# A change to a kernel

A Trainium2 kernel in raw Bass. Each change is traced through the code before it is run; then its result is given, and at the end why.

## The inputs

From the reference program:

~~~python
D_MODEL = 1024
BATCH = 1
SEQ = 256
DEPTH = 4
DEC_BATCH = 8
DEC_SEQ = 8
PAST_LEN = 1024
PAGE_SIZE = 128
N_HEADS = 16
HEAD_DIM = D_MODEL // N_HEADS
D_FF = 2816
RMS_EPS = 1e-6
ROPE_THETA = 10000.0
N_MIXERS = 4
LAYER_PATTERN = ('chunk_mlp', 'swa', 'short_conv', 'nsa')
CM_WIDTH = D_MODEL
CM_CHUNK = 128
CM_GROUPS = 4
SWA_KV_HEADS = 2
SWA_WINDOW = 128
SC_WIDTH = D_MODEL
SC_CONV_W = 3
NSA_KV_HEADS = 2
NSA_CMP_LEN = 32
NSA_CMP_STRIDE = 16
NSA_CMP_HIDDEN = 256
NSA_SEL_LEN = 64
NSA_SEL_TOP = 16
NSA_WINDOW = 128
NSA_Q_BLOCK_PROMPT = 64
NSA_Q_BLOCK_SAMPLE = 1
NEG_INF = -1e30
FORCE_SCORE = 1e9
kernel_name = 'hybrid_chunkmlp_swa_shortconv_nsa_decode_step'
_drawn_inputs = setup_inputs
def setup_inputs(seed: int = 0) -> dict:
    key = jax.random.key(seed)
    ks = iter(jax.random.split(key, 32))
    def nrm(shape, scale):
        return jax.random.normal(next(ks), shape, jnp.float32) * scale
    n_pages = PAST_LEN // PAGE_SIZE
    n_used = DEC_BATCH * n_pages
    n_pool = n_used + n_used // 4
    qd = N_HEADS * HEAD_DIM
    page_table = jax.random.permutation(next(ks), n_pool)[:n_used].reshape(DEC_BATCH, n_pages).astype(jnp.int32)
    return {
        'x_prompt': nrm((BATCH, SEQ, D_MODEL), 1.0),
        'x_sample': nrm((DEC_BATCH, DEC_SEQ, D_MODEL), 1.0),
        'cache_swa_kv': nrm((DEC_BATCH, SWA_WINDOW, 2, SWA_KV_HEADS, HEAD_DIM), 1.0),
        'state_conv': nrm((DEC_BATCH, SC_CONV_W - 1, SC_WIDTH), 1.0),
        'cache_nsa_kv': nrm((n_pool, PAGE_SIZE, 4, NSA_KV_HEADS, HEAD_DIM), 1.0),
        'cache_nsa_win_kv': nrm((DEC_BATCH, NSA_WINDOW, 2, NSA_KV_HEADS, HEAD_DIM), 1.0),
        'page_table': page_table,
        'norm_g': 1.0 + nrm((DEPTH, 3, D_MODEL), 0.05),
        'final_norm_g': 1.0 + nrm((D_MODEL,), 0.05),
        'ffn_in': nrm((DEPTH, 2, D_MODEL, 2 * D_FF), D_MODEL ** -0.5),
        'ffn_out': nrm((DEPTH, 2, D_FF, D_MODEL), D_FF ** -0.5),
        'cm_w_in': nrm((D_MODEL, 2 * CM_WIDTH), D_MODEL ** -0.5),
        'cm_norm_g': 1.0 + nrm((CM_WIDTH,), 0.05),
        'cm_w_s': nrm((CM_GROUPS, CM_CHUNK, CM_CHUNK), CM_CHUNK ** -0.5),
        'cm_b_s': 1.0 + nrm((CM_GROUPS, CM_CHUNK), 0.1),
        'cm_w_out': nrm((CM_WIDTH, D_MODEL), CM_WIDTH ** -0.5),
        'swa_w_qkv': nrm((D_MODEL, qd + 2 * SWA_KV_HEADS * HEAD_DIM), D_MODEL ** -0.5),
        'swa_sinks': nrm((N_HEADS,), 1.0),
        'swa_w_o': nrm((qd, D_MODEL), qd ** -0.5),
        'sc_w_in': nrm((D_MODEL, 3 * SC_WIDTH), D_MODEL ** -0.5),
        'sc_conv_w': nrm((SC_CONV_W, SC_WIDTH), SC_CONV_W ** -0.5),
        'sc_w_out': nrm((SC_WIDTH, D_MODEL), SC_WIDTH ** -0.5),
        'nsa_w_in': nrm((D_MODEL, qd + 6 * NSA_KV_HEADS * HEAD_DIM + 3 * N_HEADS), D_MODEL ** -0.5),
        'nsa_cmp_w1': nrm((2, NSA_CMP_LEN, HEAD_DIM, NSA_CMP_HIDDEN), (NSA_CMP_LEN * HEAD_DIM) ** -0.5),
        'nsa_cmp_pe': nrm((2, NSA_CMP_LEN, HEAD_DIM), 0.5),
        'nsa_cmp_w2': nrm((2, NSA_CMP_HIDDEN, HEAD_DIM), NSA_CMP_HIDDEN ** -0.5),
        'nsa_w_o': nrm((qd, D_MODEL), qd ** -0.5),
    }
def setup_inputs(seed=0):
    import zlib
    import numpy as np
    out = dict(_drawn_inputs(seed))
    spreads = {}
    factors = {}
    for name, (base, spread) in spreads.items():
        noise = np.random.default_rng([zlib.crc32(name.encode()), seed]).standard_normal(out[name].shape)
        drawn = base * np.exp(spread * noise) if base else spread * noise
        out[name] = jnp.asarray(drawn.astype(out[name].dtype))
    for name, factor in factors.items():
        out[name] = (out[name] * factor).astype(out[name].dtype)
    return out
~~~

## The kernel

This version passes the check below. Parts that the changes do not touch are left out, as marked.

~~~python
from contextlib import ExitStack
import numpy as np
import concourse.bass as bass
from concourse import mybir
F32 = mybir.dt.float32
F32R = mybir.dt.float32r
I32 = mybir.dt.int32
ACT = mybir.ActivationFunctionType
ALU = mybir.AluOpType
AX = mybir.AxisListType
P = 128
D = 1024
KT = D // P
NP_TOK = 256
NS_TOK = 64
T = NP_TOK + NS_TOK
NB, NQ = 8, 8
FF = 2816
FT = FF // P
CW = 256
EPS = 1e-6
HD = 64
SCALE = HD ** -0.5
PAST = 1024
# ... lines 25 to 30 stand in the diff
N_CMP_P = 15
N_CMP_S = 63
PRIME = 4
def const_tables():
    c = {}
# ... lines 36 to 46 left out
    pos = np.concatenate([np.arange(NP_TOK), np.tile(PAST + np.arange(NQ), NB)]).astype(np.float32)
    ang = (pos[None, :] * inv[:, None]).astype(np.float32)
    c["cos"] = np.tile(np.cos(ang), (4, 1)).astype(np.float32)
    c["sin"] = np.tile(np.sin(ang), (4, 1)).astype(np.float32)
    i = np.arange(P)[:, None]
# ... lines 52 to 58 stand in the diff
    c["m_new"] = np.concatenate([np.where((k // NQ == b) & (k % NQ <= s), 0.0, NEG) for b in range(NB)], 1)
    ok = 16 * (np.arange(40)[None, :] - 8) + 31 <= i
    c["m_cmp"] = np.where(ok, 0.0, NEG)
    c["ok_cmp"] = np.where(ok, 1.0, 0.0)
    c["sum_r"] = ((i // 64 == j // 64) & (i % NQ == j % NQ)).astype(np.float32)
    c["bd"] = (i // 64 == j // 64).astype(np.float32)
# ... lines 65 to 82 left out
def program(nc, A, O, schedule):
    ctx = ExitStack()
    with ctx:
# ... lines 86 to 113 left out
        GATE_AT = top[0]
# ... lines 115 to 117 left out
        UP_AT = top[0]
        up = sb("up", [P, 2, T])
        HIN_AT = top[0]
# ... lines 121 to 134 left out
        bank = [ctx.enter_context(nc.psum_tensor(f"bank{i}", [P, 512], F32)) for i in range(8)]
# ... lines 136 to 156 left out
        gate_silu_space, up_space, h_space = Space(GATE_AT, UP_AT), Space(UP_AT, HIN_AT), Space(HIN_AT, HIN_AT + 2 * T * 4)
        def cst(name):
            a, n = COLS[name]
            return const[:, a:a + n]
# ... lines 161 to 229 left out
        def dve_split(dve, n, i=0, step=0, k=KT):
            one = n in narrow and not step
            for half in range(1 if one else 2):
                s = (2 * n + half) % HALVES
                dve.wait_ge(hi_ready, 2 * n + half + 1 + 2 * step * i)
                dve.tensor_tensor(w_lo[:, s, 0:k, :], raw[:, n % RAW, 0:k, P * half:P * half + P],
                                  w_hi[:, s, 0:k, :].bitcast(F32), ALU.subtract).then_inc(lo_ready, 2 if one else 1)
# ... lines 237 to 251 left out
        def pe_norm(pe, norm):
# ... lines 253 to 255 left out
            pe.matmul(bank[4][:, 0:T], cst("ones"), ssum[:, :], start=True, stop=True).then_inc(stat_ready, 1)
# ... lines 257 to 286 left out
        def act_std(act, norm):
# ... lines 288 to 290 left out
            act.activation(std[:, :], bank[4][:, 0:T], ACT.Sqrt, bias=cst("eps"), scale=1.0 / D).then_inc(std_ready, 1)
        def act_x_hi(act, norm, m):
            act.activation(x_hi[:, bass.ds(m, 1), :], x[:, bass.ds(m, 1), :], ACT.Copy,
                           scale=gains[:, norm, bass.ds(m, 1)]).then_inc(xhi_ready, 1)
        def act_ffn_in(act, st):
# ... lines 296 to 298 left out
            with act.Fori(0, FT // 2) as i:
# ... lines 300 to 305 left out
                for f in range(2):
                    act.wait_ge(prod_ready, base + f + 3 + 2 * i)
                    act.activation(h_hi[:, bass.ds(2 * i + f, 1), :], h[:, f:f + 1, :], ACT.Copy).then_inc(hhi_ready, 1)
# ... lines 309 to 331 left out
        def dve_x_lo(dve, norm, m):
            dve.scalar_tensor_tensor(out=x_lo[:, bass.ds(m, 1), :], in0=x[:, bass.ds(m, 1), :],
                                     scalar=gains[:, norm, bass.ds(m, 1)], in1=x_hi[:, bass.ds(m, 1), :].bitcast(F32),
                                     op0=ALU.mult, op1=ALU.subtract).then_inc(xlo_ready, 1)
        def dve_take(dve, n, g, dst, i=0, step=0, gstep=0):
            dve.wait_ge(half_used, 2 * n + g % 2 + 1 + 2 * step * i)
            dve.tensor_tensor(dst, bank[g % BANKS][:, 0:T], rstd[:, :], ALU.mult).then_inc(evacuated, 1)
# ... lines 339 to 351 left out
        def dve_add_x(dve, n, g, m, scale, i=0, step=0):
            dve.wait_ge(half_used, 2 * n + g % 2 + 1 + 2 * step * i)
            xm = x[:, bass.ds(m, 1), :]
            dve.scalar_tensor_tensor(out=xm, in0=bank[g % BANKS][:, 0:T].rearrange("p (a t) -> p a t", a=1),
                                     scalar=scale, in1=xm, op0=ALU.mult, op1=ALU.add).then_inc(evacuated, 1)
# ... lines 357 to 383 left out
        def pool_square(pool, norm, m):
            pool.wait_ge(ssum_step, 17 * norm + 1 + 2 * m)
            pool.tensor_tensor(sq[:, :].rearrange("p (a t) -> p a t", a=1), x[:, bass.ds(m, 1), :], x[:, bass.ds(m, 1), :],
                               ALU.mult).then_inc(ssum_step, 1)
            pool.wait_ge(ssum_step, 17 * norm + 2 + 2 * m)
            pool.tensor_tensor(ssum[:, :], ssum[:, :], sq[:, :], ALU.add).then_inc(ssum_step, 1)
        def pool_ffn_in(pool, st):
            g0 = st["g0"]
            base = FT * st["ffn"]
            with pool.Fori(0, FT // 2) as i:
                for f in range(2):
# ... lines 395 to 397 left out
                    pool.tensor_tensor(h[:, f, :], silu[:, f, :], up[:, f, :], ALU.mult).then_inc(prod_ready, 1)
                for f in range(2):
# ... lines 400 to 402 left out
                    pool.tensor_tensor(h_lo[:, t, :], h[:, f:f + 1, :], h_hi[:, t, :].bitcast(F32),
                                       ALU.subtract).then_inc(hlo_ready, 1)
# ... lines 405 to 426 left out
        def pe_final(pe):
            pe.wait_ge(ssum_step, 17 * final_norm + 17)
            pe.wait_ge(std_ready, final_norm)
            pe.matmul(bank[4][:, 0:T], cst("ones"), ssum[:, :], start=True, stop=True).then_inc(stat_ready, 1)
        def dve_final(dve):
            dve_rstd(dve, final_norm)
            for m in range(KT):
                xm = x[:, m, :]
                dve.scalar_tensor_tensor(out=xm, in0=xm, scalar=gains[:, final_norm, m:m + 1], in1=rstd[:, :],
                                         op0=ALU.mult, op1=ALU.mult).then_inc(y_ready, 1)
# ... lines 437 to 474 left out
        if "cm" in kinds:
            area = Area()
# ... lines 477 to 508 left out
        def act_cm_in(act, st):
# ... lines 510 to 521 left out
            act.activation(vstd[:, :], bank[4][:, 0:T], ACT.Sqrt, bias=cst("eps"), scale=1.0 / D).then_inc(vstd_ready, 1)
# ... lines 523 to 531 left out
        def dve_cm_in(dve, st):
# ... lines 533 to 546 left out
            dve.tensor_tensor(cm_ws_s[:, :, :], cm_ws_s[:, :, :],
                              cst("tri")[0:NS_TOK, 0:NS_TOK].rearrange("p (a j) -> p a j", a=1).broadcast_to([NS_TOK, 4, NS_TOK]),
                              ALU.mult).then_inc(ws_ready, 1)
# ... lines 550 to 552 left out
            for m in range(KT):
                vm = cm_v[:, m, :]
                dve.scalar_tensor_tensor(out=vm, in0=vm, scalar=gains[:, 13, m:m + 1], in1=vrstd[:, :],
                                         op0=ALU.mult, op1=ALU.mult).then_inc(vn_ready, 1)
            for m in range(KT + 1):
                if m < KT:
# ... lines 559 to 563 left out
                    dve.tensor_tensor(y, bank[cm_banks[m % 2]][:, 0:T], cm_bs[:, m // 2, :], ALU.add).then_inc(cy_biased, 1)
                    dve.wait_ge(cy_biased, m + 1)
                    dve.tensor_tensor(y, y, cm_u[:, m, :], ALU.mult).then_inc(cy_ready, 1)
# ... lines 567 to 571 left out
        def pool_cm_in(pool, st):
            pool.wait_ge(evacuated, st["g0"])
            pool.memset(vsum[:, :], 0.0).then_inc(vsum_step, 1)
            with pool.Fori(0, KT) as m:
# ... lines 576 to 578 left out
                pool.tensor_tensor(vsq[:, :].rearrange("p (a t) -> p a t", a=1), vm, vm, ALU.mult).then_inc(vsum_step, 1)
                pool.wait_ge(vsum_step, 2 + 2 * m)
                pool.tensor_tensor(vsum[:, :], vsum[:, :], vsq[:, :], ALU.add).then_inc(vsum_step, 1)
        def pe_cm(pe, st):
            pe_in(pe, st)
            pe.wait_ge(vsum_step, 17)
            pe.matmul(bank[4][:, 0:T], cst("ones"), vsum[:, :], start=True, stop=True).then_inc(vstat_ready, 1)
# ... lines 586 to 594 left out
            pe.wait_ge(evacuated, st["g0"] + st["groups"])
# ... lines 596 to 605 left out
        if "sc" in kinds:
            area = Area()
# ... lines 608 to 669 left out
        def pool_sc_in(pool, st):
# ... lines 671 to 677 left out
            def product(m):
# ... lines 679 to 681 left out
                pool.tensor_tensor(by_sequence(sc_z[:, m, 2 + NP_TOK:], NQ + 2)[:, :, 2:NQ + 2], by_sequence(sc_c[:, f, NP_TOK:]),
                                   by_sequence(sc_h[:, f, NP_TOK:]), ALU.mult).then_inc(z_ready, 1)
            def gated(m):
# ... lines 685 to 690 left out
                pool.tensor_tensor(by_sequence(sc_y[:, f, NP_TOK:]), by_sequence(sc_b[:, m, NP_TOK:]),
                                   by_sequence(cv[:, NP_TOK + 2:], NQ + 2)[:, :, 0:NQ], ALU.mult).then_inc(sc_y_ready, 1)
            def remainder(m):
# ... lines 694 to 712 left out
        def flat1(a):
            return a.rearrange("p a n -> p (a n)")
        def turns_of(turns, c):
            return [(r, src, dst) for r, (tile, src, dst) in enumerate(turns) if tile // 2 == c]
        def pe_in_turning(pe, st, turns, between=None):
            n0, g0, norm = st["n0"], st["g0"], st["norm"]
            def turn(c):
                for r, src, _ in turns_of(turns, c):
                    pe.wait_ge(evacuated, g0 + turns[r][0] + 1)
                    pe.wait_ge(rot_sin, st["rope"] + r + 1)
                    pe.matmul(bank[5 + r % 2][:, 0:T], cst("perm"), flat1(src), start=True, stop=True).then_inc(rot_turned, 1)
# ... lines 724 to 734 left out
        def dve_in_turning(dve, st, outs, turns, between=None):
            n0, g0 = st["n0"], st["g0"]
            def turned(c):
                for r, _, dst in turns_of(turns, c):
# ... lines 739 to 741 left out
                    dve.tensor_tensor(rot_s[:, r % 2, :], bank[5 + r % 2][:, 0:T], cst("sin"), ALU.mult).then_inc(rot_sin, 1)
                    dve.wait_ge(rot_sin, at + 3)
                    dve.wait_ge(rot_cos, at + 1)
                    dve.tensor_tensor(flat1(dst), rot_c[:, r % 2, :], rot_s[:, r % 2, :], ALU.add).then_inc(rope_ready, 1)
# ... lines 746 to 755 left out
        def pool_turns(pool, st, turns):
            for r, (tile, src, _) in enumerate(turns):
# ... lines 758 to 760 left out
                pool.tensor_tensor(rot_c[:, r % 2, :], flat1(src), cst("cos"), ALU.mult).then_inc(rot_cos, 1)
        def dve_take3(dve, n, half, g, dst, i=0, step=0, gstep=0, count=1):
            dve.wait_ge(half_used, 2 * n + half + 1 + 2 * step * i)
            dve.tensor_tensor(dst, bank[g % BANKS][:, 0:T].rearrange("p (a t) -> p a t", a=1),
                              rstd[:, :].rearrange("p (a t) -> p a t", a=1), ALU.mult).then_inc(evacuated, count)
        def queries(q, t, rows, grp=None):
            return q[:, bass.ds(t, 1), rows].rearrange("p a t -> p (a t)")
# ... lines 768 to 771 left out
        def rounds(engine, order, steps):
            def run(r, k, now=True, ahead=True):
                for *when, u, names in order:
                    if ahead if when else now:
                        for name in names.split():
                            if name in steps:
                                at = r + 1 if when else r
                                steps[name](PRIME + 3 * at + u + 1, u, at, (k + 1) % 2 if when else k)
            run(-1, 1, now=False)
            with engine.Fori(0, 3) as j:
                for k in range(2):
                    run(2 * j + k, k)
            run(6, 0)
# ... lines 785 to 794 stand in the diff
        if "swa" in kinds:
            area = Area()
            at_q = area("at_q", [P, KT, T])
            at_kv = area("at_kv", [P, 2, T])
            swa_turns = [(0, at_kv[:, 0:1, :], at_kv[:, 0:1, :])]
            swa_turns += [(2 + t, at_q[:, t:t + 1, :], at_q[:, t:t + 1, :]) for t in range(KT)]
            at_vt = area("at_vt", [P, 2, P])
            at_vs = area("at_vs", [NS_TOK, P])
            at_kc = area("at_kc", [P, NB, P])
            at_vc = area("at_vc", [P, NB, P])
            at_qst = area("at_qst", [P, 3, P])
            at_vst = area("at_vst", [P, P])
            at_p = area("at_p", [P, 3, 512])
# ... lines 808 to 813 stand in the diff
            swa_landed = sem("swa_landed")
            swa_passed = sem("swa_passed")
            v_turned = sem("v_turned")
            vt_ready = sem("vt_ready")
            sink_ready = sem("sink_ready")
            q_staged = sem("q_staged")
            s_ready = sem("s_ready")
            masked = sem("masked")
            at_step = [sem(f"at_step{u}") for u in range(3)]
            vst_staged = sem("vst_staged")
            neg_ready = sem("neg_ready")
            exp_ready = sem("exp_ready")
# ... lines 826 to 836 left out
        def groups(u):
            return at_p[:, u, 0:KEYS[u]].rearrange("p (g j) -> p g j", g=2)
        def scores_at(u, grp):
            return bank[2 * u + grp][:, 0:P * (u + 1)]
        def sp_swa_load(sp):
# ... lines 842 to 844 left out
            sp.dma_start(at_sink[:, :], A["sinks"]).then_inc(swa_landed, 16)
            sp.dma_start(O["swa_passed"], A["swa_old"][:, NQ:P, :]).then_inc(swa_passed, 16)
# ... lines 847 to 849 left out
        def pe_swa(pe, st):
# ... lines 851 to 859 left out
            def scores(V, u, r, k):
                pe.wait_ge(q_staged, V)
                pe.wait_ge(masked, V - (1, 3, 2)[u])
# ... lines 863 to 884 left out
            def values(V, u, r, k):
# ... lines 886 to 900 left out
        def act_swa(act, st):
# ... lines 902 to 906 left out
            act.activation(at_vs[:, :], bank[7][0:NS_TOK, 2 * P:3 * P], ACT.Copy).then_inc(vt_ready, 1)
            for c in range(3, st["chunks"]):
                act_split(act, st["n0"] + RAW + c)
            def exps(V, u, r, k):
                act.wait_ge(neg_ready, V)
                if u < 2:
                    parts = [groups(u)[:, grp, :] for grp in range(2)]
                else:
                    parts = [at_p[:, u, 0:KEYS[u]]]
# ... lines 916 to 921 stand in the diff
                act.wait_ge(o_ready, V - 3)
                if u < 2:
                    o = act.activation(at_pt[:, u, 0:KEYS[u]], turned_bank[u][:, 0:KEYS[u]], ACT.Copy)
                else:
# ... lines 926 to 928 left out
            def outs(V, u, r, k):
                act.wait_ge(o_ready, V)
                if u < 2:
                    o = act.activation(queries(h_hi, r, slice(P * u, P * u + P)), out_bank[u][:, 0:P], ACT.Copy)
                else:
                    for grp in range(2):
                        o = act.activation(sample_rows(h_hi, grp, r), out_block(out_bank[u], grp), ACT.Copy)
# ... lines 936 to 942 stand in the diff
        def out_block(b, grp):
            return b[HD * grp:HD * grp + HD, HD * grp:HD * grp + HD].rearrange("p (t s) -> p t s", s=NQ)
        def dve_swa(dve, st):
            dve_in_turning(dve, st, [at_kv[:, t:t + 1, :] for t in range(2)] + [at_q[:, t:t + 1, :] for t in range(KT)], swa_turns)
            dve.wait_ge(swa_landed, 48)
# ... lines 948 to 991 stand in the diff
                else:
                    p = at_p[:, u, 0:KEYS[u]]
                    o = dve.tensor_scalar(p, p, at_rec[:, u, 0:1], None, ALU.mult)
                o.then_inc(p_ready, 1)
            def remainder(V, u, r, k):
                dve.wait_ge(o_hi, V)
                if u < 2:
                    rows = slice(P * u, P * u + P)
                    o = dve.tensor_tensor(queries(h_lo, r, rows), out_bank[u][:, 0:P], queries(h_hi, r, rows).bitcast(F32),
                                          ALU.subtract)
                else:
                    for grp in range(2):
# ... lines 1004 to 1021 stand in the diff
                if u == 2:
                    pool.wait_ge(swa_landed, 48)
                    pool.wait_ge(o_ready, V - 3)
                    pool.tensor_copy(at_vst[:, :], flat1(at_vc[:, bass.ds(r, 1), :])).then_inc(vst_staged, 1)
            rounds(pool, SWA_ROUND, dict(scores=stage_queries, turn=stage_values))
        N_STRIDE = 8
        HROWS = 2 * N_CMP_P + 1
        n_pages = A["pool_cmp"].shape[0]
        if "nsa" in kinds:
# ... lines 1031 to 1080 left out
            n_wv = xl("n_wv", [P, NB, P])
            n_vst = xl("n_vst", [P, P])
            n_vcst = xl("n_vcst", [64, P])
            n_qss = xl("n_qss", [P, 2, P])
            n_vs = [xl(f"n_vs{a}", [NS_TOK, P]) for a in range(2)]
# ... lines 1086 to 1091 stand in the diff
            n_pairs = w1_space("n_pairs", [P, 2, 2, NP_TOK // 2])
            n_hrow = w1_space("n_hrow", [HROWS, 2, 256])
            n_p = r3("n_p", [P, 2, 1088])
            n_ps = r3("n_ps", [P, 1344])
            n_pts = r3("n_pts", [P, 1536])
# ... lines 1097 to 1115 left out
            nmasked = sem("nmasked")
            n_step = [sem(f"n_step{a}") for a in range(3)]
# ... lines 1118 to 1126 left out
            npt_turned = sem("npt_turned")
# ... lines 1128 to 1135 left out
        def stage_pages(engine, half, b):
            if half:
                engine.wait_ge(pair_lo_ready, 4 + b + 1)
            with engine.Fori(0, NPAGES) as r:
                pg = engine.value_load(pages[0:1, bass.ds(r + NPAGES * (4 * half + b), 1)], min_val=0, max_val=n_pages - 1)
                engine.dma_start(staged_pages[b // 2][:, b % 2, bass.ds(r, 1), :],
                                 A["pool_cmp"][bass.ds(pg, 1)].rearrange("a p n -> p a n")).then_inc(staged[b], 16)
# ... lines 1143 to 1179 left out
        def pe_past(pe):
            def unit(u, then=(None, None)):
# ... lines 1182 to 1184 left out
                for ht in range(2):
                    hidden_of(pe, u, ht, bank[(2 * u + ht) % 6][:, 0:8 * N_CMP_S]).then_inc(hid_ready, 1)
# ... lines 1187 to 1195 left out
            def values(half):
# ... lines 1197 to 1245 left out
        def dve_past(dve):
# ... lines 1247 to 1252 left out
            for pp in range(16):
                for e, w in enumerate((w1_hi, w1_lo)):
                    for k in range(4):
# ... lines 1256 to 1258 left out
                        if step < 4:
                            dve.tensor_scalar(acc, src, pe_of, None, ALU.mult).then_inc(bias_step, 1)
# ... lines 1261 to 1274 left out
        def act_keep_past(act, half, kv):
            act.wait_ge(cmp_made, PRIME + 2 * half + kv + 1)
            if kv == 0:
                act.activation(kcmp_s[:, 4 * half:4 * half + 4, 0:N_CMP_S],
                               bank[6][:, 0:4 * N_CMP_S].rearrange("p (b n) -> p b n", b=4), ACT.Copy).then_inc(cmp_kept, 1)
            else:
                act.activation(vcmp_s[0:N_CMP_S, 4 * half:4 * half + 4, :],
                               bank[7][0:N_CMP_S, :].rearrange("p (b d) -> p b d", b=4), ACT.Copy).then_inc(cmp_kept, 1)
# ... lines 1283 to 1304 left out
        def sp_nsa_load(sp):
            sp.dma_start(O["win_passed"], A["win_old"][:, NQ:P, :]).then_inc(win_passed, 16)
        def sp_nsa_store(sp):
            sp.wait_ge(evacuated, nsa_st["g0"] + nsa_st["groups"])
# ... lines 1309 to 1329 left out
        def pe_nsa(pe, st):
# ... lines 1331 to 1369 left out
            def scores(V, u, r, k):
                pe.wait_ge(nq_staged, V)
                pe.wait_ge(nmasked, V - 1)
# ... lines 1373 to 1398 left out
            def turn(V, u, r, k):
# ... lines 1400 to 1402 left out
                if u < 2:
# ... lines 1404 to 1406 left out
                    pe.transpose(bank[6][0:64, 0:P], n_p[:, u, 1024:1088], ident).then_inc(npt_turned, 1)
# ... lines 1408 to 1412 left out
                tr.then_inc(npt_turned, 1)
            def values(V, u, r, k):
# ... lines 1415 to 1435 left out
        def n_groups(u, a):
            return n_p[:, u, 512 * a:512 * a + 2 * P * (u + 1)].rearrange("p (g j) -> p g j", g=2)
# ... lines 1438 to 1441 left out
        def act_nsa(act, st):
# ... lines 1443 to 1466 left out
            act.wait_ge(evacuated, st["g0"] + st["groups"])
            for a in range(2):
                act.activation(n_vt[a][:, :, :], bank[5 + a][:, 0:2 * P].rearrange("p (c n) -> p c n", c=2), ACT.Copy).then_inc(nv_ready, 1)
                act.activation(n_vs[a][:, :], bank[5 + a][0:NS_TOK, 2 * P:3 * P], ACT.Copy).then_inc(nv_ready, 1)
            def exp_of(p, u, col):
                return act.activation(p, p, ACT.Exp, bias=n_neg[:, u, col:col + 1], scale=SCALE, accum_out=n_sum[:, u, col:col + 1])
            def exps(V, u, r, k):
# ... lines 1474 to 1484 left out
            def keep(V, u, r, k):
                act.wait_ge(ns_ready, V)
                act.wait_ge(npt_turned, V - 3)
                act.activation(n_ps[:, 0:512], bank[0][:, :], ACT.Copy)
                act.activation(n_ps[:, 512:1024], bank[1][:, :], ACT.Copy).then_inc(sel_kept, 1)
            def sel_exps(V, u, r, k):
                act.wait_ge(selneg_ready, r + 1)
                exp_of(n_ps[:, 0:1088], u, 1).then_inc(selexp_ready, 1)
            def copies(V, u, r, k):
                act.wait_ge(npt_turned, V)
# ... lines 1495 to 1506 left out
                act.activation(n_pts[0:N_CMP_S, 1408:1536], bank[6][0:N_CMP_S, 3 * P:4 * P], ACT.Copy).then_inc(npt_copied, 1)
            def outs(V, u, r, k):
# ... lines 1509 to 1516 left out
        def dve_nsa(dve, st):
# ... lines 1518 to 1523 left out
            def lay():
# ... lines 1525 to 1531 left out
                dve.wait_ge(n_lay_step, 4)
                dve.tensor_reduce(n_sg[:, :, :], n_srow[:, :, :].rearrange("p k (b s) -> p b k s", s=NQ), AX.X, ALU.add)\
                    .then_inc(n_lay_step, 1)
            dve_in_turning(dve, st, [n_kv[:, t:t + 1, :] for t in range(6)] + [n_gates[:, :, :], None]
                           + [n_q[:, t:t + 1, :] for t in range(KT)], nsa_turns, between={1: pair_up, 6: lay})
# ... lines 1537 to 1578 stand in the diff
                dve.wait_ge(nexp_ready, V - PRIME)
# ... lines 1580 to 1586 stand in the diff
            def scale(V, u, r, k):
                if u == 2:
                    stepped(u, r, 11)
                    dve.wait_ge(imp_ready, r + 1)
                    for col, at, n in ((0, 1280, N_CMP_S), (2, 1088, 192), (1, 0, 1088)):
                        p = n_ps[:, at:at + n]
# ... lines 1593 to 1599 stand in the diff
                        dve.tensor_scalar(pg, pg, n_fac[:, u, col:col + 1], None, ALU.mult)
                for grp in range(2):
                    pc = n_p[:, u, 1024 + 32 * grp:1056 + 32 * grp]
                    o = dve.scalar_tensor_tensor(out=pc, in0=pc, scalar=n_fac[:, u, grp:grp + 1],
                                                 in1=cst("ok_cmp")[:, 8 - 8 * u:40 - 8 * u], op0=ALU.mult, op1=ALU.mult)
                o.then_inc(np_ready[u], 1)
            def remainder(V, u, r, k):
                dve.wait_ge(no_hi, V)
                if u < 2:
                    rows = slice(P * u, P * u + P)
                    o = dve.tensor_tensor(queries(h_lo, r, rows), bank[7][:, 0:P], queries(h_hi, r, rows).bitcast(F32), ALU.subtract)
                else:
                    for grp in range(2):
                        o = dve.tensor_tensor(sample_rows(h_lo, grp, r), out_block(bank[7], grp),
# ... lines 1614 to 1646 stand in the diff
                dve.wait_ge(no_ready, V - 3)
                dve.tensor_copy(n_vcst[0:N_CMP_S, :], one(vcmp_s[0:N_CMP_S], r))
                dve.tensor_copy(n_fac[:, u, 0:1], n_sg[:, bass.ds(r, 1), 0:1].rearrange("p a k -> p (a k)"))
                dve.wait_ge(selexp_ready, r + 1)
                dve.reciprocal(n_rec[:, u, 1:3], n_sum[:, u, 1:3]).then_inc(rec_ready, 1)
                dve.wait_ge(rec_ready, r + 1)
                dve.tensor_tensor(n_fac[:, u, 1:3], n_rec[:, u, 1:3],
                                  n_sg[:, bass.ds(r, 1), 1:3].rearrange("p a k -> p (a k)"), ALU.mult).then_inc(n_step[u], 1)
            rounds(dve, NSA_ROUND, dict(mask=mask, maxima=maxima, negate=negate, inverse=inverse, gate=gate, scale=scale,
                                        remainder=remainder, block_probs=block_probs, block_scores=block_scores,
# ... lines 1657 to 1659 left out
        def pool_nsa(pool, st):
# ... lines 1661 to 1663 left out
            pool.wait_ge(evacuated, st["g0"] + st["groups"])
            pool.wait_ge(rope_ready, 2 + st["rope"] + 10)
            def stage_queries(V, u, r, k):
                pool.wait_ge(ns_ready, V - 3)
                if u < 2:
                    rows = slice(P * u, P * u + P)
                    pool.tensor_copy(n_qst[:, u, 0, :], queries(n_q, r, rows))
                    pool.tensor_copy(n_qst[:, u, 1, :], queries(n_qr, r, rows)).then_inc(nq_staged, 1)
# ... lines 1672 to 1809 left out
def lay_out(inputs, schedule):
# ... lines 1811 to 1859 left out
    sinks = v["swa_sinks"]
    ins["sinks"] = np.concatenate([np.tile(sinks[None], (P, 1)), np.repeat(sinks, NQ)[:, None]], 1)
# ... lines 1862 to 1871 left out
    for grp in range(2):
# ... lines 1873 to 1895 left out
    return tuple(np.ascontiguousarray(a) for a in out)
# ... lines 1897 to 1906 left out
~~~

## The check

Each version is built for the chip and then run in the instruction-level simulator with its race detector on. The run must end, and the outputs must be finite and agree with the reference within bounds. A version can fail by a data race, a semaphore race, a deadlock, NaN or inf, wrong values, a read of memory that it has not written, or a refusal by the build. The simulator fills memory that was never written with NaN and refuses most reads of bytes that still belong to an earlier tile.

## Change 1, to the kernel above

~~~diff
--- before.py
+++ after.py
@@ -25,6 +25,7 @@
 PAGE = 128
 NPAGES = PAST // PAGE
 NEG = -1e30
+LOWEST = -3e38
 RAW = 2
 HALVES = 2 * RAW
 BANKS = 4
@@ -52,7 +53,7 @@
     j = np.arange(P)[None, :]
     causal = np.where(j <= i, 0.0, NEG)
     prev = np.where(j >= i, 0.0, NEG)
-    c["m_band"] = np.concatenate([prev, causal], 1)
+    c["m_band"] = np.concatenate([prev, causal, 0 * causal, causal], 1)
     s = np.arange(P)[:, None] % NQ
     c["m_old"] = np.where(j >= s, 0.0, NEG)
     k = np.arange(NS_TOK)[None, :]
@@ -785,10 +786,10 @@
             run(7, 1, ahead=False)
         SWA_ROUND = (
             ("next", 0, "scores mask"), ("next", 1, "scores"), (0, "turn copies"), (1, "turn"), (2, "turn"),
-            (0, "values"), ("next", 2, "scores"), (1, "copies"), ("next", 0, "maxima"), ("next", 1, "mask"),
-            ("next", 0, "negate"), (1, "values"), (2, "copies"), ("next", 1, "maxima"), ("next", 2, "mask"),
-            (0, "outs"), ("next", 0, "exps"), ("next", 1, "negate"), (0, "remainder"), (1, "outs"),
-            ("next", 2, "maxima negate"), ("next", 0, "total"), ("next", 1, "exps"), ("next", 2, "exps"),
+            ("next", 0, "negate"), (0, "values"), ("next", 2, "scores"), (1, "copies"), ("next", 1, "mask"),
+            (1, "values"), ("next", 1, "negate"), (2, "copies"), ("next", 2, "mask"),
+            (0, "outs"), ("next", 0, "exps"), ("next", 2, "negate"), (0, "remainder"), (1, "outs"),
+            ("next", 0, "total"), ("next", 1, "exps"), ("next", 2, "exps"),
             (2, "values"), ("next", 0, "scale"), ("next", 1, "total"), ("next", 2, "total"), (2, "outs"),
             ("next", 1, "scale"), ("next", 2, "scale"), (1, "remainder"), (2, "remainder"))
         KEYS = (2 * P, 4 * P, P + NS_TOK)
@@ -808,6 +809,9 @@
             at_pt = area("at_pt", [P, 3, 512])
             at_mx, at_neg, at_esk, at_es, at_sum, at_rec = (area("at_" + n, [P, 3, 2])
                                                             for n in ("mx", "neg", "esk", "es", "sum", "rec"))
+            at_snk = area("at_snk", [P, 3, 2])
+            at_none = area("at_none", [P, 1])
+            at_msk = area("at_msk", [P, P + NS_TOK])
             at_sink = area("at_sink", [P, 17])
             at_sink8 = area("at_sink8", [P, 17])
             turned_bank, out_bank = [bank[5], bank[6], bank[5]], [bank[7], bank[4], bank[7]]
@@ -916,6 +920,7 @@
                 for c, p in enumerate(parts):
                     act.activation(p, p, ACT.Exp, bias=at_neg[:, u, c:c + 1], scale=SCALE, accum_out=at_sum[:, u, c:c + 1])
                 w = len(parts)
+                act.wait_ge(at_step[u], 3 * r + 1)
                 act.activation(at_es[:, u, 0:w], at_esk[:, u, 0:w], ACT.Exp, scale=SCALE).then_inc(exp_ready, 1)
             def copies(V, u, r, k):
                 act.wait_ge(pt_turned, V)
@@ -936,7 +941,7 @@
                 o.then_inc(o_hi, 1)
             def scale(V, u, r, k):
                 if u < 2:
-                    act.wait_ge(at_step[u], 5 * r + 5)
+                    act.wait_ge(at_step[u], 3 * r + 3)
                     p = groups(u)[:, 1, :]
                     act.activation(p, p, ACT.Copy, scale=at_rec[:, u, 1:2]).then_inc(p1_ready[u], 1)
             rounds(act, SWA_ROUND, dict(exps=exps, copies=copies, outs=outs, scale=scale))
@@ -948,44 +953,32 @@
             dve.tensor_scalar(at_sink8[:, :], at_sink[:, :], 1.0 / SCALE, None, ALU.mult).then_inc(sink_ready, 1)
             dve.wait_ge(sink_ready, 1)
             def stepped(u, r, m):
-                dve.wait_ge(at_step[u], 5 * r + m)
-            def sinks(u, r):
-                if u == 2:
-                    return at_sink8[:, 16:17]
-                return at_sink8[:, 0:16].rearrange("p (g t) -> p g t", g=2)[:, :, bass.ds(r, 1)].rearrange("p g t -> p (g t)")
+                dve.wait_ge(at_step[u], 3 * r + m)
             def mask(V, u, r, k):
                 dve.wait_ge(s_ready, V)
                 dve.wait_ge(pt_turned, V - 3)
-                if u < 2:
-                    for grp in range(2):
-                        m = dve.tensor_tensor(groups(u)[:, grp, :], scores_at(u, grp), cst("m_band")[:, P - P * u:2 * P], ALU.add)
-                else:
-                    dve.tensor_tensor(at_p[:, u, 0:P], bank[0][:, 0:P], cst("m_old"), ALU.add)
-                    new = cst("m_new").rearrange("p (b k) -> p b k", b=NB)[:, bass.ds(r, 1), :]
-                    m = dve.tensor_tensor(at_p[:, u, P:P + NS_TOK], bank[0][:, P:P + NS_TOK], flat1(new), ALU.add)
+                dve.memset(at_none[:, :], 0.0)
+                for grp in range(1 + (u < 2)):
+                    if u < 2:
+                        p, scored, seen = groups(u)[:, grp, :], scores_at(u, grp), cst("m_band")[:, P - P * u:2 * P]
+                    else:
+                        p, scored, seen = at_p[:, u, 0:KEYS[u]], bank[0][:, 0:KEYS[u]], at_msk[:, :]
+                    m = dve.tensor_tensor_reduce(p, scored, seen, 1.0, at_snk[:, u, grp:grp + 1], ALU.add, ALU.max,
+                                                 at_mx[:, u, grp:grp + 1])
                 m.then_inc(masked, 1)
-            def maxima(V, u, r, k):
+            def negate(V, u, r, k):
                 w = 1 + (u < 2)
                 dve.wait_ge(masked, V)
-                if u < 2:
-                    dve.tensor_reduce(at_mx[:, u, :], groups(u), AX.X, ALU.max).then_inc(at_step[u], 1)
-                else:
-                    dve.tensor_reduce(at_mx[:, u, 0:1], at_p[:, u, 0:KEYS[u]], AX.X, ALU.max).then_inc(at_step[u], 1)
-                stepped(u, r, 1)
-                dve.tensor_tensor(at_mx[:, u, 0:w], at_mx[:, u, 0:w], sinks(u, r), ALU.max).then_inc(at_step[u], 1)
-            def negate(V, u, r, k):
-                w = 1 + (u < 2)
-                stepped(u, r, 2)
-                dve.tensor_tensor(at_esk[:, u, 0:w], sinks(u, r), at_mx[:, u, 0:w], ALU.subtract).then_inc(at_step[u], 1)
                 dve.tensor_scalar(at_neg[:, u, 0:w], at_mx[:, u, 0:w], -SCALE, None, ALU.mult).then_inc(neg_ready, 1)
+                dve.tensor_tensor(at_esk[:, u, 0:w], at_snk[:, u, 0:w], at_mx[:, u, 0:w], ALU.subtract).then_inc(at_step[u], 1)
             def total(V, u, r, k):
                 w = 1 + (u < 2)
                 dve.wait_ge(exp_ready, V)
                 dve.tensor_tensor(at_sum[:, u, 0:w], at_sum[:, u, 0:w], at_es[:, u, 0:w], ALU.add).then_inc(at_step[u], 1)
-                stepped(u, r, 4)
+                stepped(u, r, 2)
                 dve.reciprocal(at_rec[:, u, 0:w], at_sum[:, u, 0:w]).then_inc(at_step[u], 1)
             def scale(V, u, r, k):
-                stepped(u, r, 5)
+                stepped(u, r, 3)
                 if u < 2:
                     p = groups(u)[:, 0, :]
                     o = dve.tensor_scalar(p, p, at_rec[:, u, 0:1], None, ALU.mult)
@@ -1004,18 +997,26 @@
                         o = dve.tensor_tensor(sample_rows(h_lo, grp, r), out_block(out_bank[u], grp),
                                               sample_rows(h_hi, grp, r).bitcast(F32), ALU.subtract)
                 o.then_inc(o_lo, 1)
-            rounds(dve, SWA_ROUND, dict(mask=mask, maxima=maxima, negate=negate, total=total, scale=scale, remainder=remainder))
+            rounds(dve, SWA_ROUND, dict(mask=mask, negate=negate, total=total, scale=scale, remainder=remainder))
             dve.wait_ge(o_lo, PRIME + 24)
             dve.nop().then_inc(mixer_ready, KT)
         def pool_swa(pool, st):
             pool.wait_ge(evacuated, st["g0"])
+            pool.tensor_copy(at_msk[:, 0:P], cst("m_old"))
             pool_turns(pool, st, swa_turns)
             pool.wait_ge(rope_ready, 2 + st["rope"] + 9)
+            pool.wait_ge(sink_ready, 1)
+            pool.tensor_copy(at_snk[:, 2, 0:1], at_sink8[:, 16:17])
             def stage_queries(V, u, r, k):
                 pool.wait_ge(s_ready, V - 3)
                 if u < 2:
+                    pool.wait_ge(exp_ready, V - 3)
+                    snk = at_sink8[:, 0:16].rearrange("p (g t) -> p g t", g=2)[:, :, bass.ds(r, 1)].rearrange("p g t -> p (g t)")
+                    pool.tensor_tensor(at_snk[:, u, :], snk, snk, ALU.max)
                     pool.tensor_copy(at_qst[:, u, :], queries(at_q, r, slice(P * u, P * u + P))).then_inc(q_staged, 1)
                 else:
+                    new = cst("m_new").rearrange("p (b k) -> p b k", b=NB)[:, bass.ds(r, 1), :]
+                    pool.tensor_tensor(at_msk[:, P:P + NS_TOK], flat1(new), flat1(new), ALU.max)
                     pool.tensor_tensor(at_qst[:, u, :].rearrange("p (g t s) -> p g t s", g=2, s=NQ), sample_queries(at_q, r),
                                        cst("bd").rearrange("p (g t s) -> p g t s", g=2, s=NQ), ALU.mult).then_inc(q_staged, 1)
             def stage_values(V, u, r, k):
@@ -1086,6 +1087,8 @@
             n_mx, n_neg, n_sum, n_rec, n_fac = (up_space("n_" + s, [P, 3, 6]) for s in ("mx", "neg", "sum", "rec", "fac"))
             n_imp, n_hit, n_blk = (up_space("n_" + s, [P, 16]) for s in ("imp", "hit", "blk"))
             n_low, n_drop = (up_space("n_" + s, [P, 1]) for s in ("low", "drop"))
+            n_new = up_space("n_new", [P, 2])
+            n_none = up_space("n_none", [P, 1])
             n_srow = Space(SILU_AT, UP_AT)("n_srow", [P, 3, NS_TOK])
             n_hid = h_space("n_hid", [P, 2, 2, P])
             w1_new = w1_space("w1_new", [P, 2, 16, 256])
@@ -1537,42 +1540,42 @@
             dve.wait_ge(evacuated, st["g0"] + st["groups"])
             dve.wait_ge(n_lay_step, 5)
             dve.wait_ge(rope_ready, 2 + st["rope"] + 10)
-            band = cst("m_band")
             def stepped(u, r, m):
-                dve.wait_ge(n_step[u], (3, 3, 11)[u] * r + m)
+                dve.wait_ge(n_step[u], (4, 4, 11)[u] * r + m)
             def mask(V, u, r, k):
+                dve.wait_ge(npt_turned, V - 3)
                 dve.wait_ge(ns_ready, V)
-                dve.wait_ge(npt_turned, V - 3)
                 if u == 2:
                     m = cst("m_new").rearrange("p (b k) -> p b k", b=NB)[:, bass.ds(r, 1), :].broadcast_to([P, 2, NS_TOK])
-                    dve.tensor_tensor(n_ps[:, 1024:1152].rearrange("p (a k) -> p a k", a=2),
-                                      bank[2][:, 0:128].rearrange("p (a k) -> p a k", a=2), m, ALU.add)
-                    dve.tensor_tensor(n_ps[:, 1152:1280], bank[2][:, 128:256], cst("m_old"), ALU.add)
-                    dve.tensor_copy(n_ps[:, 1280:1280 + N_CMP_S], bank[2][:, 256:256 + N_CMP_S]).then_inc(nmasked, 1)
+                    new = n_ps[:, 1024:1152].rearrange("p (a k) -> p a k", a=2)
+                    dve.tensor_tensor(new, bank[2][:, 0:128].rearrange("p (a k) -> p a k", a=2), m, ALU.add).then_inc(n_step[u], 1)
+                    dve.tensor_tensor_reduce(n_ps[:, 1280:1280 + N_CMP_S], bank[2][:, 256:256 + N_CMP_S], cst("m_band")[:, 2 * P:2 * P + N_CMP_S],
+                                             1.0, LOWEST, ALU.add, ALU.max, n_mx[:, u, 0:1])
+                    stepped(u, r, 1)
+                    dve.tensor_reduce(n_new[:, :], new, AX.X, ALU.max).then_inc(n_step[u], 1)
+                    stepped(u, r, 2)
+                    dve.memset(n_none[:, :], 0.0)
+                    dve.tensor_tensor_reduce(n_ps[:, 1152:1280], bank[2][:, 128:256], cst("m_old"), 1.0, n_new[:, 1:2],
+                                             ALU.add, ALU.max, n_mx[:, u, 2:3]).then_inc(nmasked, 1)
                     return
                 n = P * (u + 1)
+                seen = cst("m_cmp")[:, 8 - 8 * u:40 - 8 * u].rearrange("p (g n) -> p g n", g=1).broadcast_to([P, 2, 32])
+                dve.tensor_tensor(n_p[:, u, 1024:1088].rearrange("p (g n) -> p g n", g=2),
+                                  bank[2][:, 0:64].rearrange("p (g n) -> p g n", g=2), seen, ALU.add).then_inc(n_step[u], 1)
                 for grp in range(2):
                     for a in range(2):
-                        if u and not a:
-                            dve.tensor_copy(n_groups(u, a)[:, grp, 0:P], bank[grp][:, 0:P])
-                            dve.tensor_tensor(n_groups(u, a)[:, grp, P:n], bank[grp][:, P:n], band[:, P:2 * P], ALU.add)
-                        else:
-                            dve.tensor_tensor(n_groups(u, a)[:, grp, :], bank[grp][:, n * a:n * a + n], band[:, P - P * u:2 * P], ALU.add)
-                seen = cst("m_cmp")[:, 8 - 8 * u:40 - 8 * u].rearrange("p (g n) -> p g n", g=1).broadcast_to([P, 2, 32])
-                dve.tensor_tensor(n_p[:, u, 1024:1088].rearrange("p (g n) -> p g n", g=2),
-                                  bank[2][:, 0:64].rearrange("p (g n) -> p g n", g=2), seen, ALU.add).then_inc(nmasked, 1)
+                        band = cst("m_band")[:, 2 * P:4 * P] if u and not a else cst("m_band")[:, P - P * u:2 * P]
+                        m = dve.tensor_tensor_reduce(n_groups(u, a)[:, grp, :], bank[grp][:, n * a:n * a + n], band, 1.0, LOWEST,
+                                                     ALU.add, ALU.max, n_mx[:, u, 2 * a + 2 + grp:2 * a + 3 + grp])
+                m.then_inc(nmasked, 1)
             def maxima(V, u, r, k):
+                if u < 2:
+                    stepped(u, r, 1)
+                    dve.tensor_reduce(n_mx[:, u, 0:2], n_p[:, u, 1024:1088].rearrange("p (g n) -> p g n", g=2), AX.X, ALU.max)\
+                        .then_inc(n_step[u], 1)
+            def negate(V, u, r, k):
                 dve.wait_ge(nmasked, V)
-                if u == 2:
-                    dve.tensor_reduce(n_mx[:, u, 0:1], n_ps[:, 1280:1280 + N_CMP_S], AX.X, ALU.max)
-                    dve.tensor_reduce(n_mx[:, u, 2:3], n_ps[:, 1088:1280], AX.X, ALU.max).then_inc(n_step[u], 1)
-                    return
-                for a in range(2):
-                    dve.tensor_reduce(n_mx[:, u, 2 * a + 2:2 * a + 4], n_groups(u, a), AX.X, ALU.max)
-                dve.tensor_reduce(n_mx[:, u, 0:2], n_p[:, u, 1024:1088].rearrange("p (g n) -> p g n", g=2), AX.X, ALU.max)\
-                    .then_inc(n_step[u], 1)
-            def negate(V, u, r, k):
-                stepped(u, r, 1)
+                stepped(u, r, 2)
                 cols = slice(0, 6) if u < 2 else slice(0, 3, 2)
                 dve.tensor_scalar(n_neg[:, u, cols], n_mx[:, u, cols], -SCALE, None, ALU.mult).then_inc(nneg_ready, 1)
             def inverse(V, u, r, k):
@@ -1580,7 +1583,7 @@
                 n = 6 if u < 2 else 1
                 dve.reciprocal(n_rec[:, u, 0:n], n_sum[:, u, 0:n]).then_inc(n_step[u], 1)
             def gate(V, u, r, k):
-                stepped(u, r, 2)
+                stepped(u, r, 3)
                 g = n_gt[:, u, :].rearrange("p (k g t) -> p k g t", k=3, g=2)[:, :, :, bass.ds(r, 1)].rearrange("p k g t -> p k (g t)")
                 dve.tensor_tensor(n_fac[:, u, :].rearrange("p (k g) -> p k g", k=3), n_rec[:, u, :].rearrange("p (k g) -> p k g", k=3),
                                   g, ALU.mult).then_inc(n_step[u], 1)
@@ -1593,7 +1596,7 @@
                         o = dve.tensor_scalar(p, p, n_fac[:, u, col:col + 1], None, ALU.mult)
                     o.then_inc(np_ready[u], 1)
                     return
-                stepped(u, r, 3)
+                stepped(u, r, 4)
                 for a in range(2):
                     for grp in range(2):
                         col, pg = 2 * (a + 1) + grp, n_groups(u, a)[:, grp, :]
@@ -1614,33 +1617,32 @@
                                               sample_rows(h_hi, grp, r).bitcast(F32), ALU.subtract)
                 o.then_inc(no_lo, 1)
             def block_probs(V, u, r, k):
-                stepped(u, r, 2)
+                stepped(u, r, 3)
                 p = n_ps[:, 1280:1280 + N_CMP_S]
                 dve.tensor_scalar(p, p, n_rec[:, u, 0:1], None, ALU.mult).then_inc(pc_ready, 1)
             def block_scores(V, u, r, k):
                 dve.wait_ge(imp_ready, r + 1)
                 dve.tensor_reduce(n_imp[:, 0:14], bank[4][:, 3:59].rearrange("p (b f) -> p b f", f=4), AX.X, ALU.add)\
                     .then_inc(n_step[u], 1)
-                stepped(u, r, 3)
+                stepped(u, r, 4)
                 dve.tensor_tensor(n_imp[:, 0:14], n_imp[:, 0:14], bank[4][:, 7:60:4], ALU.add).then_inc(n_step[u], 1)
             def block_mask(V, u, r, k):
-                stepped(u, r, 4)
+                stepped(u, r, 5)
                 dve.tensor_reduce(n_low[:, :], n_imp[:, 0:14], AX.X, ALU.min).then_inc(n_step[u], 1)
-                stepped(u, r, 5)
+                stepped(u, r, 6)
                 dve.scalar_tensor_tensor(out=n_hit[:, 0:14], in0=n_imp[:, 0:14], scalar=n_low[:, :], in1=cst("blk_no")[:, 1:15],
                                          op0=ALU.is_equal, op1=ALU.mult).then_inc(n_step[u], 1)
-                stepped(u, r, 6)
+                stepped(u, r, 7)
                 dve.tensor_reduce(n_drop[:, :], n_hit[:, 0:14], AX.X, ALU.max).then_inc(n_step[u], 1)
-                stepped(u, r, 7)
+                stepped(u, r, 8)
                 dve.tensor_scalar(n_blk[:, :], cst("blk_no"), n_drop[:, :], NEG, ALU.is_equal, ALU.mult).then_inc(n_step[u], 1)
             def select(V, u, r, k):
-                stepped(u, r, 8)
+                stepped(u, r, 9)
                 dve.wait_ge(sel_kept, PRIME + r + 1)
+                dve.memset(n_none[:, :], 0.0)
                 p = n_ps[:, 0:1024].rearrange("p (b j) -> p b j", b=16)
-                dve.tensor_tensor(p, p, n_blk[:, :].rearrange("p (b j) -> p b j", j=1).broadcast_to([P, 16, 64]), ALU.add)\
-                    .then_inc(n_step[u], 1)
-                stepped(u, r, 9)
-                dve.tensor_reduce(n_mx[:, u, 1:2], n_ps[:, 0:1088], AX.X, ALU.max).then_inc(n_step[u], 1)
+                dve.tensor_tensor_reduce(p, p, n_blk[:, :].rearrange("p (b j) -> p b j", j=1).broadcast_to([P, 16, 64]), 1.0,
+                                         n_new[:, 0:1], ALU.add, ALU.max, n_mx[:, u, 1:2]).then_inc(n_step[u], 1)
                 stepped(u, r, 10)
                 dve.tensor_scalar(n_neg[:, u, 1:2], n_mx[:, u, 1:2], -SCALE, None, ALU.mult).then_inc(selneg_ready, 1)
             def sel_inverse(V, u, r, k):
~~~

### Trace

1. The hunks in order.
 - `LOWEST` is added. `m_band` grows from 256 to 512 columns (zeros, then causal).
 - `SWA_ROUND` drops `maxima` and reorders mask and negate.
 - New `at_snk`, `at_none` and `at_msk` (192 columns).
 - ACT `exps` gains a wait on `at_step[u]`. ACT `scale` counts 3 per round.
 - DVE mask becomes `tensor_tensor_reduce` into `at_p` and `at_mx`. `negate` reorders its two outputs.
 - Pool fills `at_msk` and `at_snk`.
 - NSA adds `n_new` and `n_none`. Its mask fuses the maxima, and the `n_step` counts shift.

2. SWA step counts. Per round, `at_step[u]` receives 1 from the `at_esk` subtraction, 1 from the sum and 1 from the reciprocal. The waits are 3r+1 (ACT), 3r+2 before the reciprocal and 3r+3 before both scales. For r=0 they are 1, 2, 3 and for r=7 they are 22, 23, 24. Every wait has its increment earlier on DVE, so the counts agree.

3. NSA step counts.
 - u<2: the compressed mask gives 1, `maxima` 2, `inverse` 3, `gate` 4. The waits are 1, 2, 3 and 4, with 4r as the base.
 - u=2: mask gives 1 and 2, `inverse` 3, `block_scores` 4 and 5, `block_mask` 6 to 9, `select` 10. `scale` waits for 11, and the base 11 is unchanged, so `sel_inverse` supplies the eleventh.
 - `negate` for u=2 waits on `nmasked` V, which the reduction writing `n_mx[:, u, 2:3]` increments. The queue is FIFO and the other maximum is issued earlier. These counts close.

4. NSA values. `n_mx` column 2 covers 1152:1280 and starts from `n_new[:, 1:2]`, the maximum of 1088:1152, so together it is the old range 1088:1280. `select` covers 0:1024 starting from `n_new[:, 0:1]`, the maximum of 1024:1088, which is the old 0:1088. For u=1, a=0 the band is columns 256:512, zeros then causal, which matches the old copy plus causal add. The values agree.

5. PSUM operands. Each fused instruction in the two masks takes one tensor from PSUM and one from SBUF. The Trainium skill's PSUM page allows at most one tensor input from PSUM, and the pointer scalar does not count. `LOWEST` = -3e38 is finite in fp32, whose limit is about 3.4e38. Legal.

6. `at_snk` for u<2: can Pool overwrite it while DVE still uses it? Pool runs `pool.wait_ge(exp_ready, V - 3)` before writing. ACT increments `exp_ready` only after `act.wait_ge(at_step[u], 3 * r + 1)`, and that count comes from the subtraction, the last reader of `at_snk`. The mask read it earlier on the same FIFO. For u=2 it is written once. The write reaches DVE through `q_staged`, PE scores and `s_ready`. Closed by the new ACT wait.

7. `at_msk`, first write. Pool copies `m_old` into 0:128 before any staging and `m_new` into 128:192 before the `q_staged` increment of (r,2). DVE waits on `s_ready` V, which PE gives after `q_staged` V. Every byte is written before it is read.

8. `at_msk`, rewrite. The write for round r+1 follows only `pool.wait_ge(s_ready, V - 3)`, since the `exp_ready` wait stands under `u < 2`. Does anything order it after DVE mask (r,2), which reads `at_msk[:, :]`? With V = 4+3r+u+1, staging (1,2) has V=10 and waits for `s_ready` ≥ 7. That is the completion of scores (0,2), the very event that releases mask (0,2). The wait puts no order between the two.

9. Other waits Pool passes before staging (1,2):
 - Staging (1,0): `s_ready` ≥ 5 and `exp_ready` ≥ 5.
 - Staging (1,1): `s_ready` ≥ 6 and `exp_ready` ≥ 6.
 - `stage_values` (0,2): `swa_landed` 48 and `o_ready` ≥ 7-3 = 4.
 `o_ready` must start at `PRIME` = 4, since `outs` (0,0) waits for 5 after the first values. So the last wait is met at the start.

10. Does `exp_ready` = 6 imply mask (0,2)? ACT exps (0,1) needs `neg_ready` ≥ 6 and `at_step[1]` ≥ 1, both from DVE negate (0,1). DVE's order in `run(-1, 1, now=False)` is mask 0, negate 0, mask 1, negate 1, mask 2, negate 2. Negate (0,1) comes before mask (0,2), so the chain ends before the reader. ACT runs exps 0 and exps 1 with no copies or outs ahead in that prologue. No order arises there.

11. Does PE add one? Scores (0,2) waits on `masked` ≥ V-2 = 5, which is mask (0,0). Scores (1,0) waits on `masked` ≥ 7, but Pool waits on no `s_ready` of 8 before the overwrite. The chain from mask (0,2) never reaches Pool.

12. Middle round, r=3. `stage_values` (3,2) has V=16 and waits for `o_ready` ≥ 13, values (2,2) in bank 7. Bank 7 also held the output of (2,0), read by DVE remainder (2,0), which DVE issues after mask (3,2). The PE wait for that bank is left out. If it covers the remainder, the rewrite is ordered from r=1 on. At r=0 there is no earlier round, so this link is missing. After the loop the prefetch ends with staging (7,2), ordered by the same link.

13. So the overlap is between Pool's `pool.tensor_tensor(at_msk[:, P:P + NS_TOK], ...)` for r=1 and DVE's mask (0,2) reading all 192 columns. The old mask read `cst("m_new")` directly, a constant, so the hazard is new.

14. Remaining places. `at_none` and `n_none` are written by DVE alone and never read. The NSA waits swapped in `mask` both still stand before the first write. The space growth is about 0.8 KiB in the area and 1 KiB in constants. The total cannot be formed.

15. Weighing. Counts, values and operand rules close. What stays open is the unordered rewrite of `at_msk` in the first round. It is present on every schedule as a missing order, though the bytes might land late enough to give correct values. A race detector should report it before any output is compared. Forecast: a data race on `at_msk` between Pool and DVE.

Verdict before the run: it fails with a data race (chance of passing: 22 in 100).

### Result

The version was refused by the build.

~~~text
AssertionError: tensor_tensor on nc.gpsimd: max with in0 dt.float32, in1 dt.float32 and out dt.float32 has no Pool-engine datapath: with a floating-point out the Pool engine runs only pow, or add, subtract and mult on floating-point inputs (neuron-cc: NCC_IBIR766 "the Pool engine only supports pow/add/subtract/mult for float TensorTensor", or NCC_IXCG966 / NCC_IXCG083 when in0 is a 32- or 64-bit integer); use nc.vector.tensor_tensor
  line 1027, in pool_swa: rounds(pool, SWA_ROUND, dict(scores=stage_queries, turn=stage_values))
  line 781, in rounds: run(-1, 1, now=False)
  line 780, in run: steps[name](PRIME + 3 * at + u + 1, u, at, (k + 1) % 2 if when else k)
  line 1015, in stage_queries: pool.tensor_tensor(at_snk[:, u, :], snk, snk, ALU.max)
~~~

## Trying a fix

The message refuses `pool.tensor_tensor(at_snk[:, u, :], snk, snk, ALU.max)`: with a floating-point output, Pool runs only pow, add, subtract and mult. Change 1 wrote this line. It takes the maximum of a value with itself, which is a plain copy; the prologue's u=0 staging reaches it first. The same slip stands in the u=2 branch, where `flat1(new)` is maximised with itself into `at_msk`. A repair can supply two Pool copies, an operation that this function already uses with runtime slices, and the producers and their semaphores stay where they are. The refusal came before any run, so the missing order that steps 8 to 13 found is still there: staging (1,2) has V=10 and must follow mask (0,2), whose `masked` count is 7. `pool.wait_ge(masked, V - 3)` supplies exactly that.

~~~diff
--- before.py
+++ after.py
@@ -1013,9 +1013,10 @@
                     pool.wait_ge(exp_ready, V - 3)
                     snk = at_sink8[:, 0:16].rearrange("p (g t) -> p g t", g=2)[:, :, bass.ds(r, 1)].rearrange("p g t -> p (g t)")
-                    pool.tensor_tensor(at_snk[:, u, :], snk, snk, ALU.max)
+                    pool.tensor_copy(at_snk[:, u, :], snk)
                     pool.tensor_copy(at_qst[:, u, :], queries(at_q, r, slice(P * u, P * u + P))).then_inc(q_staged, 1)
                 else:
                     new = cst("m_new").rearrange("p (b k) -> p b k", b=NB)[:, bass.ds(r, 1), :]
-                    pool.tensor_tensor(at_msk[:, P:P + NS_TOK], flat1(new), flat1(new), ALU.max)
+                    pool.wait_ge(masked, V - 3)
+                    pool.tensor_copy(at_msk[:, P:P + NS_TOK], flat1(new))
                     pool.tensor_tensor(at_qst[:, u, :].rearrange("p (g t s) -> p g t s", g=2, s=NQ), sample_queries(at_q, r),
                                        cst("bd").rearrange("p (g t s) -> p g t s", g=2, s=NQ), ALU.mult).then_inc(q_staged, 1)
~~~

Both copies keep the values and leave no Pool maximum in the printed code. The new wait asks for 4 at V=7, likely met by the priming, and for 7 at V=10, which mask (0,2) gives without needing staging (1,2), so no cycle arises. The `masked` increments stay in DVE order. What weighs against a pass is a second refusal, likely over `tensor_tensor_reduce` or space, or a fault in the long NSA part; the printed counts there close. Chance of passing: 66 in 100.

The patched version passed the check.

The run confirms that the build takes both `pool.tensor_copy` lines and that the patched version passes the check, though it was not run on a chip. The patch cures the fault and keeps the fused maxima. No run tested the added `pool.wait_ge(masked, V - 3)` alone, so the race it closes is argued from the code only. That argument also rests on left-out lines, the ones that prime `s_ready`, `o_ready` and `masked`. For r=0 the wait gives up staging (r+1,2) on Pool before mask (r,2) has finished; for later rounds step 12 finds that order already there if the left-out PE wait covers the remainder.

## Why change 1 failed

The rule that decides the case is the build's, as its message states it: the ALU operation and the dtypes together settle whether Pool takes a `tensor_tensor`. Before the change no printed Pool line broke it. The DVE took the maximum with the sinks, by `tensor_tensor` with `ALU.max`, and its mask read `cst("m_new")` directly, so Pool had neither operand to fill.

On a chip. The build refuses this version, so no program exists and nothing reaches a chip.

The trace in hindsight. Steps 6, 7, 8 and 13 handled the two new Pool `tensor_tensor` instructions only as writes to be ordered. Step 13 even wrote one as `pool.tensor_tensor(at_msk[:, P:P + NS_TOK], ...)`, which dropped the operation. Step 5 tested legality only for the fused DVE instructions, and step 15 then stated that "operand rules close". No step asked whether Pool takes the operation. The printed Pool `tensor_tensor` calls of the passing kernel use only `ALU.mult`, `ALU.add` and `ALU.subtract`, so as far as the code is printed `ALU.max` was new on that engine and called for a check.

The counts in steps 8 to 11 hold on recount. The race they describe is likely real, but no run showed it: the build stopped first, and the patched version adds the missing wait. Even if real, that race could only be met after the build, so the refusal had to be ruled out before it.

To carry over. When a change adds a Pool `tensor_tensor` or moves one to Pool, read its ALU operation together with its dtypes before tracing any ordering: by the message, a floating-point output allows only pow, or add, subtract and mult on floating-point inputs, so `ALU.max` is refused even where it merely copies.
